# A change to a kernel

A Trainium2 kernel in raw Bass. Each change is traced through the code before it is run; then its result is given, and at the end why.

## The inputs

From the reference program:

~~~python
D_MODEL = 1024
BATCH = 1
SEQ = 512
DEPTH = 1
SSD_EXPAND = 2
SSD_D_INNER = SSD_EXPAND * D_MODEL
SSD_HEAD_DIM = 64
SSD_N_HEADS = SSD_D_INNER // SSD_HEAD_DIM
SSD_N_GROUPS = 4
SSD_HEADS_PER_GROUP = SSD_N_HEADS // SSD_N_GROUPS
SSD_D_STATE = 128
SSD_CONV_WIDTH = 4
SSD_CHUNK = 128
SSD_CONV_DIM = SSD_D_INNER + 2 * SSD_N_GROUPS * SSD_D_STATE
DT_MIN = 1e-3
DT_MAX = 1e-1
SC_WIDTH = D_MODEL
SC_CONV_WIDTH = 3
N_BRANCHES = 2
D_FF = 2816
FFN_CONV_WIDTH = 3
EPS = 1e-6
IN_SPLIT_SIZES = (SSD_D_INNER, SSD_CONV_DIM, SSD_N_HEADS,
                  SC_WIDTH, SC_WIDTH, SC_WIDTH, N_BRANCHES * D_MODEL)
D_IN_PROJ = sum(IN_SPLIT_SIZES)
HEAD_DIM = 64
MIX_WIDTH = D_MODEL
FOURIER_WIDTH = MIX_WIDTH // 2
ATTN_WIDTH = MIX_WIDTH - FOURIER_WIDTH
N_FOURIER_GROUPS = FOURIER_WIDTH // HEAD_DIM
N_SLOTS = ATTN_WIDTH // HEAD_DIM
DILATED_CONFIGS = ((128, 1), (512, 4), (2048, 16))
N_CFG = len(DILATED_CONFIGS)
N_ATTN_HEADS = N_SLOTS * N_CFG
NORM_EPS = 1e-6
def setup_inputs(seed=0):
    out = dict(first_inputs(seed))
    for name, value in second_inputs(seed + 1).items():
        if name != "x":
            out[name + "_2"] = value
    return out
def setup_inputs(seed=0):
    import zlib
    import numpy as np
    out = dict(_drawn_inputs(seed))
    spreads = {}
    factors = {'mix_post_g': 3.247,
     'ssd_conv_b': 8.0,
     'ssd_d': 4.335,
     'ssd_norm_g': 5.893,
     'ffn_pre_g': 2.853,
     'ffn_post_g': 3.795,
     'ffn_conv_b': 6.899,
     'norm_w_2': 6.819,
     'q_norm_w_2': 8.0,
     'k_norm_w_2': 8.0}
    for name, (base, spread) in spreads.items():
        noise = np.random.default_rng([zlib.crc32(name.encode()), seed]).standard_normal(out[name].shape)
        drawn = base * np.exp(spread * noise) if base else spread * noise
        out[name] = __import__('jax').numpy.asarray(drawn.astype(out[name].dtype))
    for name, factor in factors.items():
        out[name] = (out[name] * factor).astype(out[name].dtype)
    return out
~~~

## The kernel

This version passes the check below. Parts that the changes do not touch are left out, as marked.

~~~python
from contextlib import ExitStack
import numpy as np
import concourse.bass as bass
from concourse import mybir
ALU = mybir.AluOpType
ACT = mybir.ActivationFunctionType
AX = mybir.AxisListType
F32 = mybir.dt.float32
F32R = mybir.dt.float32r
P = 128
S = 512
NT = S // P
D = 1024
DB = D // P
KT = 8
UW = KT * P
EPS = 1e-6
SSD_HEADS, HEADS_G, GROUPS, HP, NSTATE = 32, 8, 4, 64, 128
FF_PAIRS = 2816 // P
CFG = 3
MASKED = -1e33
# ... lines 22 to 24 left out
U_MIX = U_NEXT + (GROUPS - 1) * N_GRP
N_MIX = 4 + 3 * DB
U_WO = U_MIX + N_MIX
U_UP = U_WO + DB
U_DOWN = U_UP + 2 * FF_PAIRS
U_ATT = U_DOWN + FF_PAIRS
N_ATT = 12
U_OUT = U_ATT + 4 * N_ATT
U_LAST = U_OUT + DB
UNITS = U_LAST + 1
R_UP = 1
R_ATT = R_UP + 2 * FF_PAIRS
E_GRP = 1
E_MIX = E_GRP + GROUPS * 6
E_UP = E_MIX + 3 * DB
E_ATT = E_UP + 2 * FF_PAIRS
E_OUT = E_ATT + 4 * N_ATT
UNIT_BANKS = (0, 1, 3)
# ... lines 43 to 49 stand in the diff
           ("ssd_g", 16), ("sc_w", DB * 3), ("ffn_w", 2 * FF_PAIRS * 4), ("qk_w", 24), ("dt_bias", 1),
           ("a_log", SSD_HEADS)]
COL = {}
_at = 0
for _n, _w in _widths:
# ... lines 55 to 57 left out
def build(nc, arrays):
    with ExitStack() as ctx:
        KB = 1024
        names = set()
        def at(name, offset, shape, dt=F32):
            assert name not in names
            names.add(name)
            n = 4
            for s in shape[1:]:
                n *= s
            assert BASE + offset + n <= 229344, (name, offset, n)
            return nc.alloc_sbuf_tensor_at(name, shape, dt, offset=BASE + offset)
        def area(offset, end):
# ... lines 71 to 93 left out
        w_hi = keep("w_hi", [P, 2, UW], F32R)
        w_lo = keep("w_lo", [P, 2, UW], F32R)
        H_AT = keep.end()
        h_hi = keep("h_hi", [P, DB, S], F32R)
        h_lo = keep("h_lo", [P, DB, S], F32R)
        FREE = keep.end()
# ... lines 100 to 122 left out
        ada_acc = at("ada_acc", FREE + 124 * KB, [P, D])
        g = area(FREE + 128 * KB + 128, FREE + 136 * KB + 256)
# ... lines 125 to 131 left out
        g = area(FREE + 32 * KB, FREE + 112 * KB)
# ... lines 133 to 136 left out
        hf = at("hf", FREE + 4 * KB, [P, 2, S])
        junk = at("junk", FREE, [P, D])
        g = area(FREE + 32 * KB, END)
        mix_hi = g("mix_hi", [P, DB, S], F32R)
        mix_lo = g("mix_lo", [P, DB, S], F32R)
        sc_hi = g("sc_hi", [P, DB, S], F32R)
        sc_lo = g("sc_lo", [P, DB, S], F32R)
        gts = g("gts", [P, 2, 3, S])
        mixf = g("mixf", [P, 2, S])
# ... lines 146 to 153 stand in the diff
        g = area(FREE + 16 * KB, GG_AT)
        fcv = g("fcv", [P, 4, S])
        af = g("af", [P, 2, S])
        act_hi = g("act_hi", [P, FF_PAIRS, S], F32R)
        act_lo = g("act_lo", [P, FF_PAIRS, S], F32R)
        g = area(FREE, END)
        yo_hi = g("yo_hi", [P, DB, S], F32R)
        yo_lo = g("yo_lo", [P, DB, S], F32R)
        dft = g("dft", [P, 2, NT, S // 2])
        bias = g("bias", [P, NT, 6 * P])
        wf = g("wf", [P, 4, 2 * P])
        qk = g("qk", [P, 2 * CFG, S])
        wfb = at("wfb", g.end(), [P, 4, P])
        dhd = at("dhd", g.end() + 2 * KB, [P, 2, P])
        vN = g("vN", [P, CFG, NT, P])
        sga = g("sga", [P, S])
        qk_next = g("qk_next", [P, 2 * CFG, S])
        vN_next = g("vN_next", [P, CFG, NT, P])
        sga_next = g("sga_next", [P, S])
        qsq = g("qsq", [P, S])
        qsq_hi = g("qsq_hi", [P, S], F32R)
        qsq_lo = g("qsq_lo", [P, S], F32R)
        head_r = g("head_r", [P, P], F32R)
        qrt = g("qrt", [P, 3, S])
# ... lines 178 to 187 left out
        x_res = at("x_res", H_AT, [P, NT, D])
        ps = ctx.enter_context(nc.psum_tensor("ps", [P, 8, S], F32))
        acs_dram = nc.dram_tensor("acs_dram", (SSD_HEADS, S), F32, kind="Internal").ap()
        x2_dram = nc.dram_tensor("x2_dram", (P, NT, D), F32, kind="Internal").ap()
        raw_landed = [sem(f"raw_landed{i}") for i in range(4)]
        split_hi = sem("split_hi")
        split_done = sem("split_done")
        units_done = sem("units_done")
        half_done = sem("half_done")
        evacuated = sem("evacuated")
# ... lines 198 to 244 left out
        mix_steps = sem("mix_steps")
# ... lines 246 to 251 left out
        n1, n2 = norm_sems(1), norm_sems(2)
# ... lines 253 to 255 left out
        ffn_taps = sem("ffn_taps")
# ... lines 257 to 259 left out
        x2_stored = sem("x2_stored")
        att_in = sem("att_in")
# ... lines 262 to 297 left out
        start_at_one = [group_root, chunk_steps, state_steps, mod_ready, gate_steps, biased,
                        pt_ready, decays, sc_steps, y_done, mix_steps, attended, ada_steps, units_done,
# ... lines 300 to 310 left out
            return t.rearrange("p (h c) -> p h c", h=HEADS_G)
        def permuted(t):
            return t.rearrange("p (r i) -> p i r", r=NT)
        def natural(t):
# ... lines 315 to 326 stand in the diff
            return isinstance(p, int) and p == 0
        block = ctx.enter_context(nc.Block())
        @block.sync
        def _(sp):
# ... lines 331 to 333 left out
            sp.dma_start(tab[:], arrays["table"]).then_inc(tab_in, 16)
            sp.dma_start(x_tok[:], arrays["x"]).then_inc(x_in, 16)
            for k in range(8):
                sp.dma_start(ada0[:, k], arrays["ada"][k]).then_inc(ada0_in[k], 16)
            for k in range(8):
                sp.wait_ge(ada0_steps, k + 1)
                sp.dma_start(ada0[:, k], arrays["ada"][8 + k]).then_inc(ada0_in[k], 16)
            for u in range(4):
                sp.dma_start(raw[:, u], arrays["stream"][u]).then_inc(raw_landed[u], 16)
            def stream(u, slot):
                sp.wait_ge(split_done, u - 3)
                src = arrays["stream"][bass.ds(u, 1)].rearrange("u p w -> (u p) w")
                sp.dma_start(raw[:, slot], src).then_inc(raw_landed[slot], 16)
            def load_ada(a, n):
                sp.wait_ge(ada_steps, 1 + 16 * a + max(n - 2, 0))
                src = arrays["ada"][bass.ds(16 + 8 * a + n // 2, 1)].rearrange("m p w -> (m p) w")
# ... lines 350 to 365 left out
            done = U_WO
# ... lines 367 to 369 left out
                    stream(done + 4 * i + s, (done + s) % 4)
            for u in range(done + 4 * loops, UNITS):
                stream(u, u % 4)
        @block.gpsimd
# ... lines 374 to 380 stand in the diff
                                            ALU.mult).then_inc(split_hi, 1)
                for hv in range(2):
                    w = slice(hv * S, (hv + 1) * S)
                    pool.wait_ge(split_hi, 2 * u + hv + 1)
# ... lines 385 to 408 stand in the diff
            def unit(u, slot, bank, free=None, x_hi=h_hi, x_lo=h_lo, k0=0, tiles=KT, at_k=0, start=True,
                     stop=True, last=True, signal=None, each=None):
                if at_k == 0:
                    pe.wait_ge(split_done, u + 1)
                if free is not None:
                    pe.wait_ge(*free)
                for k in range(tiles):
                    if each is not None:
                        pe.wait_ge(each[0], each[1] + each[2] * k)
                    w = slice((at_k + k) * P, (at_k + k + 1) * P)
                    nc.tensor.matmul(ps[:, bank], w_hi[:, slot, w], x_hi[:, k0 + k],
                                     start=start and k == 0, stop=False)
                    nc.tensor.matmul(ps[:, bank], w_hi[:, slot, w], x_lo[:, k0 + k], start=False, stop=False)
                    mm = nc.tensor.matmul(ps[:, bank], w_lo[:, slot, w], x_hi[:, k0 + k],
                                          start=False, stop=stop and k == tiles - 1)
                if signal is not None:
                    mm.then_inc(signal, 1)
                elif last:
                    mm.then_inc(units_done, 1)
            def tiles(u, slot, bank, x_hi, x_lo, at_, of, ready=False, free=None, start=False, signal=None):
                if ready:
                    pe.wait_ge(split_done, u + 1)
# ... lines 431 to 493 left out
            def group(g, first):
                def u_(s):
                    return U_GRP + s if first else U_NEXT + N_GRP * (g - 1) + s
                def conv(j):
                    bank = UNIT_BANKS[(j + 2) % 3 if first else j % 3]
# ... lines 499 to 522 left out
                def turn(c):
# ... lines 524 to 527 left out
                    cols = slice(c * P, (c + 1) * P)
# ... lines 529 to 540 left out
                def outputs(c):
# ... lines 542 to 545 left out
                    for h in range(HEADS_G):
                        rows, hc = slice(64 * (h % 2), 64 * (h % 2) + 64), slice(h * HP, (h + 1) * HP)
# ... lines 548 to 601 left out
            for i, part in enumerate(MIX_PARTS):
# ... lines 603 to 609 left out
                if i in (16, 25):
# ... lines 611 to 614 left out
                    for hv in range(2):
                        mm = nc.tensor.matmul(ps[:, 4 + hv], ones[:], dgc[:, m, hv * S:(hv + 1) * S], start=True,
# ... lines 617 to 623 left out
                    continue
                if part == (0, 2):
                    pe.wait_ge(sc_lo_ready, 2)
                sc = part[1] == 2
# ... lines 628 to 727 stand in the diff
                        mm = nc.tensor.matmul(out, dhd[:, m], wfb[:, b], start=True, stop=True)
                mm.then_inc(wf_sums, 1)
            def half(p, x):
                j = x // 2
                u = U_ATT + N_ATT * p + j
                if x % 2 == 0:
                    tiles(u, (U_ATT + j) % 2, (R_ATT + j) % 2, h_hi, h_lo, range(0, 4), range(0, 4),
                          ready=True, free=(evacuated, E_ATT + N_ATT * p + j - 1), start=True)
                    return
                tiles(u, (U_ATT + j) % 2, (R_ATT + j) % 2, h_hi, h_lo, range(4, 8), range(4, 8), signal=units_done)
                follow(p, j)
            def follow(p, j):
                if 1 <= j <= 6:
                    m = j - 1
                    pe.wait_ge(qsq_split, 6 * p + m + 1)
                    if m == 0:
                        pe.wait_ge(head_ready, 1)
                    if m:
                        pe.wait_ge(qk_root, 6 * p + m)
                    elif not is_first(p):
                        pe.wait_ge(yf_steps, 4 * p - 2)
                    nc.tensor.matmul(ps[:, 7], head_r[:], qsq_hi[:], start=True, stop=False)
                    nc.tensor.matmul(ps[:, 7], head_r[:], qsq_lo[:], start=False, stop=True).then_inc(qk_total, 1)
                if 7 <= j <= 9:
                    c = j - 7
                    pe.wait_ge(evacuated, E_ATT + N_ATT * p + 6 + c + 1)
                    if c:
                        pe.wait_ge(v_ready, 3 * p + c)
                    else:
                        pe.wait_ge(qk_root, 6 * p + 6)
                    for t in range(NT):
                        mm = nc.tensor.transpose(ps[:, 7, t * P:(t + 1) * P], vT[:, t * P:(t + 1) * P], ident)
                    mm.then_inc(v_turned, 1)
                if j >= 10:
                    m = j - 10
                    if m:
                        pe.wait_ge(fv_ready, 2 * p + 1)
                    else:
                        pe.wait_ge(v_ready, 3 * p + 3)
                        pe.wait_ge(wf_ready, 2)
                        pe.wait_ge(evacuated, E_ATT + N_ATT * p + 10)
                    for t in range(2 * m, 2 * m + 2):
                        mm = nc.tensor.matmul(ps[:, 7, (t % 2) * 256:(t % 2) * 256 + 256], ufT[:, t * P:(t + 1) * P],
                                              blocks(wf, p), start=True, stop=True)
                    mm.then_inc(fv_done, 1)
# ... lines 773 to 780 left out
            def scores(a, r):
# ... lines 782 to 786 left out
                for out_bank, at_, cfg, keys in ((0, 0, 0, slice(0, S)), (1, 0, 1, q), (1, P, 2, q)):
                    for h in range(2):
                        rows = slice(64 * h, 64 * h + 64)
                        width = S if cfg == 0 else P
                        mm = nc.tensor.matmul(ps[:, 2 + 2 * h + out_bank, at_:at_ + width], qk[rows, cfg, q],
                                              qk[rows, CFG + cfg, keys], start=True, stop=True)
# ... lines 793 to 804 left out
            def attend(a, r):
# ... lines 806 to 809 left out
                for m in range(6):
                    cfg, tile = (0, m) if m < 4 else (m - 3, r)
                    for h in range(2):
                        rows = slice(64 * h, 64 * h + 64)
                        mm = nc.tensor.matmul(ps[rows, 6, r * P:(r + 1) * P], vN[:, cfg, tile, rows],
# ... lines 815 to 824 stand in the diff
                for r in range(NT):
                    scores(a, r)
                    half(a + 1, 6 * r)
                    half(a + 1, 6 * r + 1)
# ... lines 829 to 837 left out
            def out_turn(n):
                pe.wait_ge(evacuated, E_OUT + n + 1)
# ... lines 840 to 847 left out
            def out_tiles(n, last):
                u, bank = U_OUT + n, (R_ATT + n) % 2
# ... lines 850 to 881 left out
            slot = U_LAST % 2
            for hv in range(2):
                w = slice(hv * S, (hv + 1) * S)
                for t in range(NT):
                    bank = 4 * hv + t
# ... lines 887 to 894 left out
        def _(act):
# ... lines 896 to 916 left out
            A(dtr[:, 0], ps[0:SSD_HEADS, 0], ACT.Identity,
              bias=tab[0:SSD_HEADS, COL["dt_bias"]:COL["dt_bias"] + 1]).then_inc(evacuated, 1)
            def group(g, first):
# ... lines 920 to 929 left out
                def bias_in(j):
# ... lines 931 to 933 left out
                    bank = ps[:, UNIT_BANKS[(j + 2) % 3 if first else j % 3]]
# ... lines 935 to 952 left out
                def decay(c):
# ... lines 954 to 956 left out
                    for h in range(HEADS_G):
                        A(dec[:, c % 3, h], abc[:, c % 3, h], ACT.Relu,
                          bias=acsN[:, c, bass.ds(HEADS_G * g + h, 1)], scale=-1.0)
# ... lines 960 to 1050 left out
            for i, part in enumerate(MIX_PARTS):
# ... lines 1052 to 1055 left out
                act.wait_ge(units_done, 1 + U_MIX + i + 1)
                if m == 0 and j >= 2:
                    act.wait_ge(mix_steps, 1 + 4 * (j - 2) + 3)
                A(gts[:, j % 2, m], ps[:, UNIT_BANKS[n_use % 3]],
                  ACT.Sigmoid if m < 2 else ACT.Copy).then_inc(evacuated, 1)
# ... lines 1061 to 1069 left out
                if i in (17, 26):
                    h = (17, 26).index(i)
                    act.wait_ge(gg_spread, h + 1)
                    A(halves(gg[:, h]), ps[:, 4:6], ACT.Copy).then_inc(gg_ready, 1)
            mix_his(DB - 1)
            act.wait_ge(mix_steps, 1 + 32)
            act.dma_start(xr[:], arrays["x_classes"]).then_inc(x2_in, 16)
            act.wait_ge(coef_ready, 3)
            A(small[:, 24:25], eps[:, 0:1], ACT.Sqrt)
            def norm(n, unit_no, then, scale, shift):
                def root(m, first, r):
                    act.wait_ge(n["squared"], m + 1)
                    A(small[:, first + 4 + r:first + 5 + r], small[:, first + r:first + 1 + r],
                      ACT.Sqrt, bias=eps[:, 0:1], scale=1.0 / D).then_inc(n["root"], 1)
                def product(r, m):
                    if r < NT - 1:
                        act.wait_ge(n["product"], r + 1)
                    else:
                        act.wait_ge(units_done, 1 + unit_no + 1)
                    A(halves(br[:, r]), banks_of(r), ACT.Square, accum_out=small[:, 8 + r:9 + r]).then_inc(n["squared"], 1)
                    root(m, 8, r)
                def residual(r, m):
                    act.wait_ge(n["added"], r + 1)
                    A(br[:, r], xr[:, r], ACT.Square, accum_out=small[:, 20 + r:21 + r]).then_inc(n["squared"], 1)
                    root(m, 20, r)
                def full(r):
                    act.wait_ge(n["turned"], r + 1)
                    if r >= 2:
                        act.wait_ge(n["lo"], 2 * (r - 2) + 2)
                    for b in range(4, DB):
# ... lines 1100 to 1127 stand in the diff
            def up_round(i):
                def tap_in(j):
                    act.wait_ge(units_done, 1 + U_UP + 4 * i + j + 1)
                    if not is_first(i):
                        act.wait_ge(ffn_steps, 4 * (i - 1) + 2 * (j // 2) + 1)
                    A(fcv[:, j], ps[:, j], ACT.Identity, bias=col("ffn_w", 16 * i + 4 * j + 3),
                      scale=col("ffn_w", 16 * i + 4 * j + 2)).then_inc(evacuated, 1)
                def silu(p):
                    act.wait_ge(ffn_taps, 16 * i + 8 * p + 4)
                    A(fcv[:, 2 * p], fcv[:, 2 * p], ACT.Silu).then_inc(ffn_silu, 1)
                def hi(p):
                    act.wait_ge(ffn_steps, 4 * i + 2 * p + 1)
                    A(blocks(act_hi, 2 * i + p), af[:, p], ACT.Copy).then_inc(act_hi_ready, 1)
# ... lines 1141 to 1144 left out
                hi(0)
                tap_in(3)
                silu(1)
                hi(1)
            up_round(0)
            with act.Fori(1, FF_PAIRS // 2) as i:
# ... lines 1151 to 1161 stand in the diff
                for m in range(2):
                    A(wf[:, 2 * m:2 * m + 2], ps[:, 2 + m].rearrange("p (b w) -> p b w", b=2),
# ... lines 1164 to 1170 stand in the diff
                        act.wait_ge(qk_total, 6 * p + j)
                    if j == 0 and not first:
                        act.wait_ge(qk_moved, p)
                    A(qk_next[:, j], bank, ACT.Copy)
                    A(qsq[:], bank, ACT.Square)
                    A(qsq_hi[:], bank, ACT.Square).then_inc(evacuated, 1)
                elif j < 9:
                    if not (first and j == 6):
                        act.wait_ge(v_turned, 3 * p + j - 6)
                    A(vT[:], bank, ACT.Copy).then_inc(evacuated, 1)
                elif j == 9:
                    if not first:
                        act.wait_ge(fv_done, 2 * p)
                    A(ufT[:], bank, ACT.Copy).then_inc(evacuated, 1)
                elif j == 10:
                    if not first:
                        act.wait_ge(yf_steps, 4 * p - 1)
                    A(sgf[:], bank, ACT.Silu).then_inc(evacuated, 1)
                else:
                    if not first:
                        act.wait_ge(gate_moved, p)
                    A(sga_next[:], bank, ACT.Silu).then_inc(evacuated, 1)
# ... lines 1193 to 1199 left out
                if 7 <= j <= 9:
# ... lines 1201 to 1204 left out
                    A(vN_next[:, c], ps[:, 7].rearrange("p (t w) -> p t w", t=NT), ACT.Copy).then_inc(v_ready, 1)
                if j >= 10:
# ... lines 1207 to 1210 left out
                    A(fv[:, 2 * m:2 * m + 2], ps[:, 7].rearrange("p (t w) -> p t w", t=2),
                      ACT.Copy).then_inc(fv_ready, 1)
            def move_v(p):
                act.wait_ge(v_ready, 3 * p + 3)
                if not is_first(p):
                    act.wait_ge(attended, 1 + 4 * p)
                A(vN[:], vN_next[:], ACT.Copy).then_inc(v_moved, 1)
            def exp(a, r, h):
                act.wait_ge(biased, 1 + 8 * a + 2 * r + h + 1)
                A(pr[:, h], pr[:, h], ACT.Exp, bias=stat[:, h, 0:1], scale=-1.0,
                  accum_out=stat[:, h, 1:2]).then_inc(exped, 1)
            def pt_out(a, r, h):
                act.wait_ge(p_turned, 1 + 8 * a + 2 * r + h + 1)
                act.wait_ge(attended, 1 + 4 * a + r)
                A(pt[:, h], ps[:, 4:6].rearrange("p b w -> p (b w)")[:, 0:6 * P], ACT.Copy).then_inc(pt_ready, 1)
            def scale_bias(r):
                A(bias[:, r], bias[:, r], ACT.Copy, scale=0.25).then_inc(bias_scaled, 1)
            def take_odd(a):
                act.wait_ge(ft_done, a + 1)
                A(todd[:], ps[:, 7, S // 2:S], ACT.Copy).then_inc(odd_ready, 1)
            def hi_fourier(a):
                act.wait_ge(yf_steps, 4 * a + 3)
                A(blocks(yo_hi, a), yf[:], ACT.Copy).then_inc(yf_hi_ready, 1)
# ... lines 1234 to 1244 stand in the diff
            act.wait_ge(att_in, 16 * 2)
            with act.Fori(0, 3) as a:
                for r in range(NT):
                    exp(a, r, 0)
# ... lines 1249 to 1261 left out
            act.wait_ge(units_done, 1 + U_OUT)
            for hv in range(2):
                cols = slice(hv * S, (hv + 1) * S)
                act.dma_start(x_res[:, :, cols], x2_dram[:, :, cols]).then_inc(x_res_in[hv], 16)
            def take_out(n):
                act.wait_ge(units_done, 1 + U_OUT + n + 1)
                if n >= 2:
                    act.wait_ge(out_turned, n - 1)
                A((ufT, sgf)[n % 2][:], ps[:, (R_ATT + n) % 2], ACT.Copy).then_inc(evacuated, 1)
# ... lines 1271 to 1287 left out
            for hv in range(2):
                for t in range(NT):
                    cols = slice(hv * S, (hv + 1) * S)
                    act.wait_ge(out_steps, 4 * hv + t + 1)
                    act.dma_start(out[:, t, cols], x_res[:, t, cols]).then_inc(out_stored, 16)
            act.wait_ge(out_stored, 16 * 8)
        @block.vector
        def _(dve):
            V = nc.vector
            TT, STT, TS = V.tensor_tensor, V.scalar_tensor_tensor, V.tensor_scalar
# ... lines 1298 to 1360 left out
            def ada_piece(a, n):
                k, hv = n // 2, n % 2
# ... lines 1363 to 1402 left out
            def group(g, first):
# ... lines 1404 to 1406 left out
                def taps(j):
                    dve.wait_ge(conv_biased, 6 * g + j + 1)
                    bank = UNIT_BANKS[(j + 2) % 3 if first else j % 3]
# ... lines 1410 to 1556 left out
            last = GROUPS - 1
# ... lines 1558 to 1568 left out
            def mix(j):
                at_ = 4 * j
# ... lines 1571 to 1575 left out
                TT(mixf[:, j % 2], gts[:, j % 2, 0], gts[:, j % 2, 2], ALU.add).then_inc(mix_steps, 1)
                dve.wait_ge(mix_hi_ready, j + 1)
                TT(permuted(mix_lo[:, j]), natural(mixf[:, j % 2]), permuted(mix_hi[:, j]).bitcast(F32),
                   ALU.subtract).then_inc(mix_steps, 1)
# ... lines 1580 to 1598 left out
            TT(coef[:, 3], mod[:, 40:48], col("f_post", 0, DB), ALU.mult).then_inc(coef_ready, 1)
# ... lines 1600 to 1603 left out
            def norm(n, m, scale, shift):
# ... lines 1605 to 1609 left out
                def residual(r, k):
                    inverse(k, 16, r)
                    STT(halves(br[:, r]), banks_of(r), small[:, 16 + r:17 + r], halves(gg[:, m]), ALU.mult,
                        ALU.mult).then_inc(n["scaled"], 1)
                    dve.wait_ge(n["scaled"], r + 1)
                    TT(xr[:, r], xr[:, r], br[:, r], ALU.add).then_inc(n["added"], 1)
                def rows(r, k):
                    inverse(k, 28, r)
                    TS(br[:, r], xr[:, r], small[:, 28 + r:29 + r], None, ALU.mult).then_inc(n["rows"], 1)
                def full(r):
                    dve.wait_ge(n["turned"], r + 1)
                    if r >= 2:
                        dve.wait_ge(n["lo"], 2 * (r - 2) + 2)
                    for b in range(4):
# ... lines 1624 to 1651 stand in the diff
            def up_round(i):
                for p in range(2):
                    for j in (2 * p, 2 * p + 1):
                        dve.wait_ge(evacuated, E_UP + 4 * i + j + 1)
                        for k, late in ((1, 1), (0, 2)):
                            if k == 0:
                                dve.wait_ge(ffn_taps, 16 * i + 4 * j + 2)
                            w = col("ffn_w", 16 * i + 4 * j + k)
                            same, before = slice(late * P, S), slice(0, S - late * P)
                            STT(fcv[:, j, same], ps[:, j, before], w, fcv[:, j, same], ALU.mult,
                                ALU.add).then_inc(ffn_taps, 1)
                            carried = fcv[:, j, 0:late * P].rearrange("p (r i) -> p r i", r=late)[:, :, 1:P]
                            past = ps[:, j, S - late * P:S].rearrange("p (r i) -> p r i", r=late)[:, :, 0:P - 1]
                            STT(carried, past, w, carried, ALU.mult, ALU.add).then_inc(ffn_taps, 1)
                    dve.wait_ge(ffn_taps, 16 * i + 8 * p + 8)
                    dve.wait_ge(ffn_silu, 2 * i + p + 1)
                    TT(af[:, p], fcv[:, 2 * p], fcv[:, 2 * p + 1], ALU.mult).then_inc(ffn_steps, 1)
                    dve.wait_ge(act_hi_ready, 2 * i + p + 1)
                    TT(blocks(act_lo, 2 * i + p), af[:, p], blocks(act_hi, 2 * i + p).bitcast(F32),
                       ALU.subtract).then_inc(ffn_steps, 1)
            up_round(0)
            with dve.Fori(1, FF_PAIRS // 2) as i:
# ... lines 1674 to 1681 left out
            def split_squares(p, j):
                dve.wait_ge(evacuated, E_ATT + N_ATT * p + j + 1)
                if not (is_first(p) and j == 0):
                    dve.wait_ge(qk_total, 6 * p + j)
                TT(qsq_lo[:], qsq[:], qsq_hi[:].bitcast(F32), ALU.subtract).then_inc(qsq_split, 1)
# ... lines 1687 to 1691 left out
            def move_gate(p):
                dve.wait_ge(evacuated, E_ATT + N_ATT * p + 12)
                V.tensor_copy(sga[:], sga_next[:]).then_inc(gate_moved, 1)
            def split_y(source, gate, y, steps, hi_ready, pair, at_block):
                TT(y[:], source, gate, ALU.mult).then_inc(steps, 1)
                dve.wait_ge(hi_ready, pair + 1)
                TT(blocks(yo_lo, at_block), y[:], blocks(yo_hi, at_block).bitcast(F32),
                   ALU.subtract).then_inc(steps, 1)
# ... lines 1700 to 1780 left out
            for m in range(8):
                hv, t = m // 4, m % 4
# ... lines 1783 to 1785 left out
def lay_out(i):
# ... lines 1787 to 1797 left out
    units = []
# ... lines 1799 to 1863 left out
    dft = np.stack([np.cos(early), np.sin(early)]).reshape(2, NT, P, S // 2).transpose(2, 0, 1, 3)
# ... lines 1865 to 1868 left out
    dist = np.full((P, NT, 6 * P), MASKED)
# ... lines 1870 to 1890 left out
def kernel(**inputs):
    import concourse.bacc as bacc
    from concourse.bass_utils import run_bass_kernel_spmd
    arrays = {k: np.ascontiguousarray(v) for k, v in lay_out(inputs).items()}
# ... lines 1895 to 1900 left out
~~~

## The check

Each version is built for the chip and then run in the instruction-level simulator with its race detector on. The run must end, and the outputs must be finite and agree with the reference within bounds. A version can fail by a data race, a semaphore race, a deadlock, NaN or inf, wrong values, a read of memory that it has not written, or a refusal by the build. The simulator fills memory that was never written with NaN and refuses most reads of bytes that still belong to an earlier tile.

## Change 1, to the kernel above

~~~diff
--- before.py
+++ after.py
@@ -43,7 +43,7 @@
 LAST_Y = "y"
 MIX_PARTS = ([(0, 0), (0, 1), (1, 0), (1, 1), (0, 2), (1, 2)] + [LAST_Y] * 4 +
              [(j, m) for j in range(2, DB) for m in range(3)])
-OUTER = 5
+OUTER, AHEAD = 5, 4
 OUT_TILES = (0, 1, 2, 4, 5, 6, 3)
 _widths = [("ident", P), ("causal", P), ("head_ones", P), ("c", DB), ("ada_b", 48), ("g_pre", DB),
            ("g_post", DB), ("f_pre", DB), ("f_post", DB), ("nw2", DB), ("conv", 24 * 5), ("d_skip", 16),
@@ -146,8 +146,11 @@
         xr = at("xr", FREE, [P, NT, D])
         br = at("br", FREE + 16 * KB, [P, NT, D])
         hn = at("hn", FREE + 96 * KB, [P, 2, D])
-        wx_hi = at("wx_hi", FREE + 72 * KB, [P, OUTER - 2, UW], F32R)
-        wx_lo = at("wx_lo", FREE + (72 + 4 * (OUTER - 2)) * KB, [P, OUTER - 2, UW], F32R)
+        def wide(stage, offsets):
+            return [(at(f"{stage}{o}_hi", FREE + o * KB, [P, UW], F32R),
+                     at(f"{stage}{o}_lo", FREE + (o + 4) * KB, [P, UW], F32R)) for o in offsets]
+        wide_o = wide("wo", (64, 72, 80, 88, 104, 112, 120))
+        wide_d = wide("wd", (116, 72, 80, 88, 32, 40, 48))
         dgc = at("dgc", FREE + 116 * KB, [P, 2, D])
         GG_AT = FREE + 128 * KB + 128
         gg = at("gg", GG_AT, [P, 2, D])
@@ -315,12 +318,23 @@
             return t.rearrange("p (i r) -> p i r", r=NT)
         def halves(t):
             return t.rearrange("p (h s) -> p h s", h=2)
-        def weights(slot):
-            if slot < 2:
-                return w_hi[:, slot], w_lo[:, slot]
-            return wx_hi[:, slot - 2], wx_lo[:, slot - 2]
-        def outer_slots(u):
-            return [2 + m for m in range(OUTER - 2)] + [(u + m) % 2 for m in (OUTER - 2, OUTER - 1)]
+        pair_slots = [(w_hi[:, i], w_lo[:, i]) for i in range(2)]
+        home = {U_WO + 1: (wide_o[5], U_WO - 1), U_WO + 2: (pair_slots[0], U_WO),
+                U_WO + 3: (wide_o[0], U_WO), U_WO + 4: (wide_o[1], U_WO), U_WO + 5: (wide_o[2], U_WO),
+                U_WO + 6: (wide_o[3], U_WO), U_WO + 7: (pair_slots[1], U_WO + 1),
+                U_UP: (wide_o[5], U_WO + 2), U_UP + 1: (wide_o[4], U_WO + 2), U_UP + 2: (wide_o[6], U_WO + 2),
+                U_UP + 3: (pair_slots[0], U_WO + 3), U_UP + 4: (pair_slots[1], U_UP),
+                U_DOWN + 14: (wide_d[0], U_DOWN + 12), U_DOWN + 15: (wide_d[3], U_DOWN + 12),
+                U_DOWN + 16: (wide_d[2], U_DOWN + 12), U_DOWN + 17: (wide_d[1], U_DOWN + 12),
+                U_DOWN + 18: (pair_slots[1], U_DOWN + 13), U_DOWN + 19: (pair_slots[0], U_DOWN + 14),
+                U_DOWN + 20: (wide_d[0], U_DOWN + 15), U_DOWN + 21: (wide_d[2], U_DOWN + 17),
+                U_ATT: (wide_d[4], U_DOWN + 12), U_ATT + 1: (wide_d[5], U_DOWN + 12),
+                U_ATT + 2: (wide_d[6], U_DOWN + 14), U_ATT + 3: (wide_d[3], U_DOWN + 16),
+                U_ATT + 4: (pair_slots[1], U_ATT), U_ATT + 5: (pair_slots[0], U_ATT)}
+        def home_of(u):
+            return home.get(u, (pair_slots[u % 2], u - 1))
+        def att_bank(p, j):
+            return (R_ATT + j) % 2 + (2 if is_first(p) and j in (2, 3) else 0)
         def banks_of(r):
             return ps[:, 2 * r:2 * r + 2]
         def is_first(p):
@@ -374,7 +388,7 @@
         def _(pool):
             def split(u, raw_slot, slot, landed):
                 pool.wait_ge(raw_landed[raw_slot], landed)
-                hi, lo = weights(slot)
+                hi, lo = slot
                 for hv in range(2):
                     w = slice(hv * S, (hv + 1) * S)
                     nc.gpsimd.tensor_scalar(hi[:, w], raw[:, raw_slot, w], 1.0, 1.0, ALU.mult,
@@ -385,24 +399,21 @@
                     ins = nc.gpsimd.tensor_tensor(lo[:, w], raw[:, raw_slot, w], hi[:, w].bitcast(F32),
                                                   ALU.subtract)
                 ins.then_inc(split_done, 1)
-            def slot_and_users(u):
-                for end, dead in ((U_UP, U_WO), (U_ATT, U_DOWN + 12)):
-                    m = u - (end - OUTER)
-                    if 0 <= m < OUTER - 2:
-                        return 2 + m, dead
-                    if OUTER - 2 <= m < OUTER:
-                        before = [v for v in range(end - OUTER - 2, end - OUTER) if v % 2 == u % 2][0]
-                        return u % 2, before + 1
-                return u % 2, u - 1
             pool.wait_ge(setup, 1)
-            split(0, 0, 0, 16)
-            split(1, 1, 1, 16)
+            split(0, 0, pair_slots[0], 16)
+            split(1, 1, pair_slots[1], 16)
             pool.wait_ge(row_stats, 4)
             pool.wait_ge(h_lo_ready, DB)
             nc.gpsimd.memset(ssd_acc[:], 0.0).then_inc(acc_cleared, 1)
             for u in range(2, UNITS):
-                slot, users = slot_and_users(u)
-                pool.wait_ge(units_done, 1 + users)
+                slot, dead = home_of(u)
+                pool.wait_ge(units_done, 1 + dead)
+                if u == U_UP + 1:
+                    pool.wait_ge(mix_steps, 1 + 4 * DB)
+                if u == U_UP + 4:
+                    pool.wait_ge(n1["lo"], DB)
+                if u == U_ATT + 4:
+                    pool.wait_ge(n2["lo"], DB)
                 split(u, u % 4, slot, 16 * (u // 4 + 1))
         @block.tensor
         def _(pe):
@@ -628,100 +639,96 @@
                 unit(u, u % 2, UNIT_BANKS[len(frees) % 3], frees[-3], sc_hi if sc else h_hi, sc_lo if sc else h_lo)
                 n_mix += 1
                 frees.append((evacuated, E_MIX + n_mix))
-            def by_class(u, slot, x_hi, x_lo, opens=None):
+            def by_class(u, x_hi, x_lo, opens=None):
                 pe.wait_ge(split_done, u + 1)
                 for r in (opens or range(NT)):
                     if opens and opens[r]:
                         pe.wait_ge(*opens[r])
-                    mm = one_class(r, slot, x_hi, x_lo, opens is not None, False)
+                    mm = one_class(r, u, x_hi, x_lo, opens is not None, False)
                 mm.then_inc(units_done, 1)
-            def one_class(r, slot, x_hi, x_lo, first, last):
+            def one_class(r, u, x_hi, x_lo, first, last):
                 q = slice(r * P, (r + 1) * P)
-                hi, lo = weights(slot)
+                hi, lo = home_of(u)[0]
                 for hv in range(2):
                     out, w = ps[:, 2 * r + hv], slice(hv * S, (hv + 1) * S)
                     nc.tensor.matmul(out, x_hi[:, q], hi[:, w], start=first, stop=False)
                     nc.tensor.matmul(out, x_hi[:, q], lo[:, w], start=False, stop=False)
                     mm = nc.tensor.matmul(out, x_lo[:, q], hi[:, w], start=False, stop=last)
                 return mm
-            def class_pass(r, u, operands, n, ms):
-                slots = outer_slots(u)
-                for m in ms:
-                    if r == 0:
-                        pe.wait_ge(split_done, u + m + 1)
-                    mm = one_class(r, slots[m], *operands[m], False, m == OUTER - 1)
-                    if r == NT - 1:
-                        mm.then_inc(units_done, 1)
-                    elif m == OUTER - 1:
-                        mm.then_inc(n["product"], 1)
             def turn_rows(n, r):
                 pe.wait_ge(n["rows"], r + 1)
                 for b in range(DB):
                     mm = nc.tensor.transpose(ps[:, 2 * r + b // 4, b % 4 * P:(b % 4 + 1) * P],
                                              br[:, r, b * P:(b + 1) * P], ident)
                 mm.then_inc(n["turned"], 1)
-            def two_classes(u, bank, pair, n):
-                if pair == 0:
+            def two_classes(u, bank, pair, n, ks=range(KT)):
+                if pair == 0 and ks[0] == 0:
                     pe.wait_ge(split_done, u + 1)
-                cols, slot = slice(2 * pair * P, 2 * (pair + 1) * P), u % 2
-                for k in range(KT):
+                cols = slice(2 * pair * P, 2 * (pair + 1) * P)
+                hi, lo = home_of(u)[0]
+                for k in ks:
                     if k % 4 == 0:
-                        pe.wait_ge(n["lo"], 4 * pair + 3 + k // 4)
+                        pe.wait_ge(n["lo"], ((3, 4), (6, 8))[pair][k // 4])
                     w = slice(k * P, (k + 1) * P)
-                    nc.tensor.matmul(ps[:, bank, cols], w_hi[:, slot, w], h_hi[:, k, cols],
+                    nc.tensor.matmul(ps[:, bank, cols], hi[:, w], h_hi[:, k, cols],
                                      start=(pair == 0 and k == 0), stop=False, skip_group_check=True)
-                    nc.tensor.matmul(ps[:, bank, cols], w_hi[:, slot, w], h_lo[:, k, cols], start=False, stop=False,
+                    nc.tensor.matmul(ps[:, bank, cols], hi[:, w], h_lo[:, k, cols], start=False, stop=False,
                                      skip_group_check=True)
-                    mm = nc.tensor.matmul(ps[:, bank, cols], w_lo[:, slot, w], h_hi[:, k, cols], start=False,
+                    mm = nc.tensor.matmul(ps[:, bank, cols], lo[:, w], h_hi[:, k, cols], start=False,
                                           stop=(k == KT - 1), skip_group_check=True)
-                if pair:
+                if pair and ks[-1] == KT - 1:
                     mm.then_inc(units_done, 1)
-            def across_norm(n, u, operands, units, banks):
-                every = range(OUTER)
-                class_pass(0, u, operands, n, every)
-                class_pass(1, u, operands, n, every)
-                class_pass(2, u, operands, n, every)
+            def across_norm(n, u, operands, units, banks, then):
+                def step(m, r):
+                    if r == 0:
+                        pe.wait_ge(split_done, u + m + 1)
+                    mm = one_class(r, u + m, *operands[m], False, m == OUTER - 1)
+                    if r == NT - 1:
+                        mm.then_inc(units_done, 1)
+                    elif m == OUTER - 1:
+                        mm.then_inc(n["product"], 1)
+                for m, r in ((0, 0), (1, 0), (2, 0), (3, 0), (0, 1), (1, 1), (4, 0), (2, 1), (3, 1), (4, 1)):
+                    step(m, r)
+                for m in range(4):
+                    step(m, 2)
                 turn_rows(n, 0)
-                class_pass(3, u, operands, n, range(3))
+                step(4, 2)
+                step(0, 3)
                 turn_rows(n, 1)
-                class_pass(3, u, operands, n, range(3, OUTER))
+                for m in range(1, OUTER):
+                    step(m, 3)
+                two_classes(units, banks[0], 0, n)
+                two_classes(units + 1, banks[1], 0, n)
                 turn_rows(n, 2)
-                two_classes(units[0], banks[0], 0, n)
-                two_classes(units[1], banks[1], 0, n)
+                two_classes(units + 2, banks[2], 0, n, range(4))
                 turn_rows(n, 3)
-                two_classes(units[0], banks[0], 1, n)
-                two_classes(units[1], banks[1], 1, n)
+                two_classes(units + 2, banks[2], 0, n, range(4, KT))
+                two_classes(units + 3, banks[3], 0, n)
+                for m in range(AHEAD):
+                    two_classes(units + m, banks[m], 1, n)
+                    then(m)
             for k in range(DB - OUTER):
                 pe.wait_ge(mix_steps, 1 + 4 * (k + 1))
                 if k == 0:
                     pe.wait_ge(gg_ready, 2)
-                if k == 0:
-                    by_class(U_WO, U_WO % 2, mix_hi[:, 0], mix_lo[:, 0],
-                             {3: None, 2: None, 1: (evacuated, E_UP), 0: None})
-                else:
-                    by_class(U_WO + k, (U_WO + k) % 2, mix_hi[:, k], mix_lo[:, k])
+                by_class(U_WO + k, mix_hi[:, k], mix_lo[:, k],
+                         {3: None, 2: None, 1: (evacuated, E_UP), 0: None} if k == 0 else None)
             pe.wait_ge(mix_steps, 1 + 4 * DB)
             across_norm(n1, U_WO + DB - OUTER, [(mix_hi[:, k], mix_lo[:, k]) for k in range(DB - OUTER, DB)],
-                        (U_UP, U_UP + 1), (0, 1))
-            for j in (2, 3):
-                unit(U_UP + j, (U_UP + j) % 2, j)
+                        U_UP, (0, 1, 2, 3), lambda m: None)
             with pe.Fori(1, FF_PAIRS // 2) as i:
                 for j in range(4):
                     unit(U_UP + 4 * i + j, (U_UP + j) % 2, j, (ffn_taps, 16 * (i - 1) + 4 * j + 4))
             pe.wait_ge(n1["lo"], DB)
             for k in range(FF_PAIRS - OUTER):
                 pe.wait_ge(ffn_steps, 2 * k + 2)
-                if k == 0:
-                    by_class(U_DOWN, U_DOWN % 2, act_hi[:, 0], act_lo[:, 0],
-                             {2: None, 3: None, 0: (ffn_taps, 8 * FF_PAIRS - 8), 1: (ffn_taps, 8 * FF_PAIRS)})
-                else:
-                    by_class(U_DOWN + k, (U_DOWN + k) % 2, act_hi[:, k], act_lo[:, k])
+                by_class(U_DOWN + k, act_hi[:, k], act_lo[:, k],
+                         {2: None, 3: None, 0: (ffn_taps, 8 * FF_PAIRS - 8), 1: (ffn_taps, 8 * FF_PAIRS)}
+                         if k == 0 else None)
             pe.wait_ge(ffn_steps, 2 * FF_PAIRS)
-            across_norm(n2, U_DOWN + FF_PAIRS - OUTER,
-                        [(act_hi[:, k], act_lo[:, k]) for k in range(FF_PAIRS - OUTER, FF_PAIRS)],
-                        (U_ATT, U_ATT + 1), (R_ATT % 2, (R_ATT + 1) % 2))
             def head_transforms():
                 pe.wait_ge(wf_in, 16 * 2)
+                pe.wait_ge(evacuated, E_ATT + 4)
                 for b in range(4):
                     for m in range(2):
                         out = ps[:, 2 + b // 2, (b % 2) * 256 + m * P:(b % 2) * 256 + (m + 1) * P]
@@ -815,10 +822,12 @@
                                               pt[:, h, m * P:(m + 1) * P], start=(r == 0 and m == 0),
                                               stop=(m == 5), skip_group_check=True)
                 mm.then_inc(attended, 1)
-            follow(0, 1)
-            for x in range(4, 2 * N_ATT):
+            across_norm(n2, U_DOWN + FF_PAIRS - OUTER,
+                        [(act_hi[:, k], act_lo[:, k]) for k in range(FF_PAIRS - OUTER, FF_PAIRS)],
+                        U_ATT, [att_bank(0, j) for j in range(AHEAD)], lambda j: follow(0, j))
+            for x in range(8, 2 * N_ATT):
                 half(0, x)
-                if x == 7:
+                if x == 9:
                     head_transforms()
             pe.wait_ge(att_in, 16 * 2)
             with pe.Fori(0, 3) as a:
@@ -1100,28 +1109,31 @@
                         ins = A(hn[:, r % 2, b * P:(b + 1) * P], ps[:, 2 * r + 1, (b - 4) * P:(b - 3) * P],
                                 ACT.Identity, scale=scale(b), **shift(b))
                     ins.then_inc(n["full_act"], 1)
-                def hi(r):
-                    for hv in range(2):
-                        act.wait_ge(n["full_act" if hv else "full_dve"], r + 1)
-                        A(h_hi[:, 4 * hv:4 * hv + 4, r * P:(r + 1) * P],
-                          hn[:, r % 2, hv * S:(hv + 1) * S].rearrange("p (b i) -> p b i", b=4),
-                          ACT.Copy).then_inc(n["hi"], 1)
+                def hi(r, hv):
+                    act.wait_ge(n["full_act" if hv else "full_dve"], r + 1)
+                    A(h_hi[:, 4 * hv:4 * hv + 4, r * P:(r + 1) * P],
+                      hn[:, r % 2, hv * S:(hv + 1) * S].rearrange("p (b i) -> p b i", b=4),
+                      ACT.Copy).then_inc(n["hi"], 1)
                 product(0, 0)
-                residual(0, 1)
-                product(1, 2)
+                product(1, 1)
+                residual(0, 2)
                 residual(1, 3)
+                full(0)
+                hi(0, 0)
+                hi(0, 1)
                 product(2, 4)
-                full(0)
-                hi(0)
-                residual(2, 5)
                 full(1)
-                hi(1)
-                product(3, 6)
+                hi(1, 0)
+                hi(1, 1)
+                product(3, 5)
+                residual(2, 6)
+                residual(3, 7)
                 full(2)
-                hi(2)
-                residual(3, 7)
                 full(3)
-                hi(3)
+                hi(2, 0)
+                hi(3, 0)
+                hi(2, 1)
+                hi(3, 1)
                 then()
             norm(n1, U_WO + DB - 1, lambda: None, lambda b: coef[:, 2, b:b + 1],
                  lambda b: {"bias": mod[:, 24 + b:25 + b]})
@@ -1151,11 +1163,10 @@
                 up_round(i)
             A(small[:, 31:32], eps[:, 0:1], ACT.Sqrt)
             def loads():
+                act.dma_start(x2_dram, xr[:]).then_inc(x2_stored, 16)
+                act.wait_ge(n2["lo"], DB)
                 act.dma_start(wfb[:], arrays["w_fourier"]).then_inc(wf_in, 16)
                 act.dma_start(dhd[:], arrays["dft_head"]).then_inc(wf_in, 16)
-                act.dma_start(x2_dram, xr[:]).then_inc(x2_stored, 16)
-                act.dma_start(dft[:], arrays["dft"]).then_inc(att_in, 16)
-                act.dma_start(bias[:], arrays["dist"]).then_inc(att_in, 16)
             norm(n2, U_DOWN + FF_PAIRS - 1, loads, lambda b: col("nw2", b), lambda b: {})
             def take_head_transforms():
                 act.wait_ge(wf_sums, 1)
@@ -1164,7 +1175,7 @@
                       ACT.Copy).then_inc(wf_ready, 1)
             def take(p, j):
                 act.wait_ge(units_done, 1 + U_ATT + N_ATT * p + j + 1)
-                bank = ps[:, (R_ATT + j) % 2]
+                bank = ps[:, att_bank(p, j)]
                 first = is_first(p)
                 if j < 6:
                     if not (first and j == 0):
@@ -1234,11 +1245,13 @@
             def hi_attention(a):
                 act.wait_ge(ya_steps, 1 + 2 * a + 1)
                 A(blocks(yo_hi, 4 + a), ya[:], ACT.Copy).then_inc(ya_hi_ready, 1)
-            act.wait_ge(n2["lo"], DB)
             A(head_r[:], head_ones, ACT.Copy).then_inc(head_ready, 1)
             for j in range(N_ATT):
                 take(0, j)
                 if j == 4:
+                    act.dma_start(dft[:], arrays["dft"]).then_inc(att_in, 16)
+                    act.dma_start(bias[:], arrays["dist"]).then_inc(att_in, 16)
+                if j == 5:
                     take_head_transforms()
             act.wait_ge(x2_stored, 16)
             move_v(0)
@@ -1624,28 +1637,31 @@
                         ins = TS(hn[:, r % 2, b * P:(b + 1) * P], ps[:, 2 * r, b * P:(b + 1) * P], scale(b), shift(b),
                                  ALU.mult, *((ALU.add,) if shift(b) is not None else ()))
                     ins.then_inc(n["full_dve"], 1)
-                def lo(r):
-                    for hv in range(2):
-                        dve.wait_ge(n["hi"], 2 * r + hv + 1)
-                        at_ = (slice(None), slice(4 * hv, 4 * hv + 4), slice(r * P, (r + 1) * P))
-                        TT(h_lo[at_], hn[:, r % 2, hv * S:(hv + 1) * S].rearrange("p (b i) -> p b i", b=4),
-                           h_hi[at_].bitcast(F32), ALU.subtract).then_inc(n["lo"], 1)
+                def lo(r, hv, hi_no):
+                    dve.wait_ge(n["hi"], hi_no)
+                    at_ = (slice(None), slice(4 * hv, 4 * hv + 4), slice(r * P, (r + 1) * P))
+                    TT(h_lo[at_], hn[:, r % 2, hv * S:(hv + 1) * S].rearrange("p (b i) -> p b i", b=4),
+                       h_hi[at_].bitcast(F32), ALU.subtract).then_inc(n["lo"], 1)
                 residual(0, 0)
-                rows(0, 1)
-                residual(1, 2)
+                residual(1, 1)
+                rows(0, 2)
                 rows(1, 3)
+                full(0)
+                lo(0, 0, 1)
+                lo(0, 1, 2)
+                full(1)
+                lo(1, 0, 3)
+                lo(1, 1, 4)
                 residual(2, 4)
-                full(0)
-                lo(0)
-                rows(2, 5)
-                full(1)
-                lo(1)
-                residual(3, 6)
+                residual(3, 5)
+                rows(2, 6)
+                rows(3, 7)
                 full(2)
-                lo(2)
-                rows(3, 7)
                 full(3)
-                lo(3)
+                lo(2, 0, 5)
+                lo(3, 0, 6)
+                lo(2, 1, 7)
+                lo(3, 1, 8)
             dve.wait_ge(x2_in, 16)
             dve.wait_ge(gg_ready, 2)
             norm(n1, 0, lambda b: coef[:, 2, b:b + 1], lambda b: mod[:, 24 + b:25 + b])
~~~

### Trace

1. The diff by hunk.
- `AHEAD = 4` is added.
- `wx_hi/wx_lo` give way to seven 8 KB pairs `wide_o` and seven `wide_d` at FREE offsets.
- `home`, `home_of`, `att_bank` replace `weights` and `outer_slots`.
- Pool's `split` takes a pair, waits `units_done >= 1 + dead`, and has three extra waits.
- The PE functions read `home_of(u)`; `across_norm` interleaves and runs four units ahead, in banks 0..3.
- The separate `unit(U_UP+2/3)` go; `half(0,x)` starts at 8; `head_transforms` moves to x == 9 with a new wait.
- ACT and DVE norm orders change, and the load DMAs move.

2. Constants. DB = 8, OUTER = 5, FF_PAIRS = 22. U_UP = U_WO+8, U_DOWN = U_UP+44, U_ATT = U_DOWN+22. The outer units are U_WO+3..7 and U_DOWN+17..21.

3. Space of `wide_o`, relative to FREE in KB: 64-72, 72-80, 80-88, 88-96, 104-112, 112-120, 120-128. hn is 96-104, br 16-32, xr 0-16. gg starts at 128 KB+128. Mix buffers start at 32: mix_hi 32-48, mix_lo 48-64, sc_hi 64-80, sc_lo 80-96, gts 96-108, mixf 108-112. dgc is 116-124, ada_acc 124-128. The names `wo64_hi` and so on are distinct, and 128 KB stays below gg.

4. Who is dead when `wide_o` is written? `wo112` for U_WO+1 waits for units_done of U_WO-1 complete, the last mix unit. It covers 112-120, thus half of dgc's 116-124. dgc is read by the ones-matmuls at i = 16, 25, before the last mix unit in PE order, and matmuls complete in order. So that closes. wo64..88 (U_WO+3..6, dead U_WO) cover sc_hi/sc_lo, read by the sc mix units; all are before U_WO. DVE/ACT writers of sc precede those reads. It closes.

5. wo104 (U_UP+1) covers 104-112: gts tail and mixf. Its extra wait `mix_steps, 1 + 4 * DB` means all mix steps are done, including the mix_lo subtraction that reads mixf. ACT's `mix_his` reads mixf too, but the DVE step waits `mix_hi_ready, j + 1` first. wo120 (U_UP+2), 120-128, covers dgc's tail and ada_acc; ada_acc is used for the modulations, needed by `coef_ready` and gg. Does anything still write ada_acc at that time? gg_ready 2 was waited on by PE before U_WO, and dead is U_WO+2. The modulation for the ffn (mod 24-32, 40-48) comes from ada; coef 3 uses mod[:,40:48] on DVE, as printed. The ada code is left out; it sits before or within mix, and mix_steps 33 was met earlier in Pool's program order (U_UP+1). It closes as far as is visible.

6. Slot reuse against `dead` for U_WO. Default home is pair_slots[u%2], dead u-1: U_WO waits for the unit U_WO-1, and goes to parity p0 = U_WO%2. What is that parity? U_MIX = U_NEXT + 3*N_GRP, with U_NEXT in a left-out line. N_MIX = 28, even. `tiles(u, (U_ATT + j) % 2 ...)` gives no value. The up loop uses `(U_UP + j) % 2` and U_UP has U_WO's parity; U_DOWN and U_ATT too. `home[U_WO+2]` = slot 0 dead U_WO and `home[U_WO+7]` = slot 1 dead U_WO+1.
- If U_WO is even: U_WO is in slot 0, so U_WO+2 into slot 0 after U_WO is right. Slot 1's last user is U_WO-1, complete.
- If odd: U_WO is in slot 1, and slot 0's last is U_WO-1. Safe as well, since U_WO+7 waits for U_WO+1.

7. Up the chain: U_UP in wo112, dead U_WO+2 (U_WO+1 was its user). U_UP+3 in slot 0, dead U_WO+3; its user U_WO+2 is by then complete. U_UP+4 in slot 1, dead U_UP; last user U_WO+7, complete before. U_UP+5 defaults to pair_slots[(U_UP+5)%2], dead U_UP+4, with the loop reading `(U_UP + j) % 2` for U_UP+4i+j. For U_UP+4 the loop reads slot (U_UP)%2.

8. That needs slot 1 = U_UP%2, so U_UP must be odd. Then U_UP+4 is slot 1 and U_UP+5 is slot 0, whose user was U_UP+3: dead U_UP+4 covers it. Is U_UP odd? Check with the attention homes: `U_ATT+4: pair_slots[1]`, `U_ATT+5: pair_slots[0]`, and `half` reads `(U_ATT + j) % 2`; again odd. U_DOWN+18 slot 1, +19 slot 0 as well. Independent evidence: UNITS comments fix nothing more. Unit counts: one dt unit at 0, then U_GRP = 1 plausibly; GROUPS groups. If N_GRP covers all groups equally, U_WO = 1 + 4*N_GRP + 28, odd. The line is left out, but the removed `by_class` used `U_WO % 2`, and the homes agree only with odd.

9. Down homes with odd U_DOWN. U_DOWN+12 is slot 1, +13 slot 0 (dead +12, holder +11). +14 is wd116, dead +12; +15 wd88, +16 wd80, +17 wd72, dead +12. +18 in slot 1 dead +13: user +12 done. +19 in slot 0 dead +14: user +13 done. +20 in wd116 dead +15: user +14 done. +21 in wd80 dead +17: user +16 done. U_ATT in wd32, U_ATT+1 in wd40, dead +12; U_ATT+2 in wd48 dead +14; U_ATT+3 in wd88 dead +16: user +15 done. U_ATT+4 slot 1 dead U_ATT: user +18 done.

10. What do wd regions overwrite? The FFN area starts at 16: fcv 16-24, af 24-28, act_hi 28-72, act_lo 72-116, then wd116 at 116-124, below GG. wd32..48 covers act_hi 32-56: pairs (32-28)/2 = 2 to 13. wd32-40 holds pairs 2..5, wd40 pairs 6..9, both dead after +12. wd48 covers pairs 10..13; dead +14. act_lo: wd72 pairs 0..3, wd80 4..7, wd88 8..11, dead +12. All read. br 16-32 overlaps fcv, af, and act pairs 0,1: used after. hn 96-104 overlaps act_lo pairs 12..15; outer pairs 17..21 are act_lo 106-116, act_hi 62-72. hn is untouched by wides. wo120 ends at 128.

11. Does the FFN write act before wide_o is read? act_hi spans 28-72 and act_lo 72-116, overlapping wo64 (pair 18), wo104, and so on. ACT's up_round waits for units; last wide readers are U_UP..U_UP+2 in wo112, wo104, wo120. wo104 holds pairs 16..19 of act_lo; written in round 8, after U_UP+1. fcv 16-24 is written by tap_in(0) after U_UP is done, which follows all br reads by transposes of row 3. Good. hn reads: act_lo pairs 12+ written in late rounds.

12. Pool order deadlock. Pool is serial. U_UP+4 waits `n1["lo"], DB`; lo is eight increments over r, hv, and needs only PE to reach `turn_rows(3)`. PE before that needs U_UP, +1, +2. Those splits precede. U_UP+3 split before +4 as well. raw: `stream(u)` waits split_done u-3, fine. U_UP+1 waits mix_steps 33, which DVE's mix steps reach. Why is n1 lo waited: br/xr? slot 1 needs no more. Harmless.

13. PE and banks in `across_norm`. Row r uses banks 2r, 2r+1. Order: step(4,0) after (1,1): `n["product"]` 1; step(4,1) gives 2; step(4,2) 3; step(4,3) is units_done. turn_rows(0) comes after (3,2): writes banks 0,1, waits n rows 1. ACT: product(0,0), product(1,1) waits product 2, met before. DVE rows(0,2): needs root no. 2, whose ACT residual(0,2) needs added 1 from residual(0,0). DVE residual(1,1) needs product(1). No PE dependence beyond step(4,1). No cycle.

14. The units: two_classes(units, bank 0, pair 0) waits lo 3 for k = 0. Lo order: (0,0)=1, (0,1)=2, (1,0)=3, (1,1)=4. lo 3 covers hv 0 of rows 0,1; 4 covers k 4..7. Bank 0 at that time: the turned row 0 has been read by full(0) before lo. Bank 1: full_act. lo(0,1) waits hi 2, hi(0,1) waits full_act 1. Good. Bank 1 for units+1 likewise. units+2 in bank 2: turned row 1 low, read by full(1): lo 3 implies full_dve 2; bank 3: lo 4 implies full_act 2, and units+3 k=0 waits only lo 3, but it follows units+2 k=4, which waited 4. Closed.

15. turn_rows(2) writes banks 4,5 after product(2) and residual(2) via rows 3. Rows count: rows(2,6) is the third. DVE residual(2,4) waits product 2's root 5 = `product(2, 4)`. ACT reaches product(2,4) after hi(0,0) and hi(0,1), which wait full_dve 1 and full_act 1. DVE full(0) waits turned 1: PE did turn 0. full(1) on DVE: turned 2 needs step(0,3), turn_rows(1). ACT product(2,4) waits product 3: step(4,2), before. ACT product(3,5) waits units_done of the last outer unit, before two_classes. DVE residual(3,5) follows: root 6. ACT residual(2,6) waits added 3. Numbers match: DVE rows 6,7 against ACT residual 6,7.

16. The `n["lo"]` guard in full: r=2 waits lo 2, met; r=3 waits lo 4. DVE full(3) waits 2*1+2 = 4. hn slot r%2: row 2 in slot 0, row 3 in slot 1. Hi order: hi(2,0)=5, hi(3,0)=6, hi(2,1)=7, hi(3,1)=8; lo waits 5,6,7,8. Pair 1 waits (6, 8): k<4 needs lo(2,0), lo(3,0), i.e. 6. Right. ACT full(2) overwrites hn after lo 2. Right.

17. turn_rows(3) waits rows 4, placed after two_classes(units+2, k 0..3), which needs U_UP+2's split. Pool has done that: its `dead` is U_WO+2. For the second norm the `dead` of U_ATT+2 is U_DOWN+14; of U_ATT+3 +16. Fine. The bits: pair 0 with start clears bank 0; pair 1 columns 256-511 then overwrite where bits are clear. Units' start in banks 2 and 3 in partial halves: `start=(pair == 0 and k == 0)`. ks range(4,8) has k=4, no start. Good; banks 0-7 are distinct from turned rows 2,3 (4..7).

18. After: units_done order. U_UP+m increments at pair 1 in order m. Then `tap_in(2)` waits for U_UP+3. Fori i=1, U_UP+4 in bank 0 waits ffn_taps 4. Fine.
ACT's up_round writes fcv over br rows 0,1: br reads done. ACT up_round tap_in(0) runs after hi(3,1).

19. Second norm's banks: att_bank(0,j): R_ATT = 45, odd, so 1, 0, 3, 2. Bank clearance for two_classes: first unit in bank 1 waits lo 3 only. Bank 1 holds turned row 0's upper half, read by full_act(0); lo 3 follows lo 2, hence hi(0,1). Closed. Third bank 3: lo 3 waited then 4; its start write at k=0 needs only lo 3 — but the earlier units' k=4 waited lo 4. Closed.

20. `then(m)` = follow(0, j): j=0 none; j=1: waits qsq_split 1, head_ready, writes bank 7. ACT must `take(0,0)`; before it, `loads()` waits n2 lo 8, then issues DMAs. Turned row 3 in bank 7 is read before hi(3,1)/lo 8. follow(0,1) follows two_classes(units+1, pair 1), which waited lo 8. follow(0,2): qsq_split 2 needs take 1, and take 1 needs qk_total 1 (follow 1) with units_done U_ATT+1. follow(0,3): m=2, qk_root 2. No cycle. DVE split_squares(0,1) needs evacuated +2 and qk_total 1. Good.

21. half(0,8): j=4, bank 1, free `(evacuated, E_ATT + 3)`: needs U_ATT's bank 1 read, evacuated ≥ E_ATT+1. j=5 bank 0: E_ATT+4. Good. Slots: U_ATT+4 slot 1 and (U_ATT+4)%2 = 1. follow(0,4) at x=9, then head_transforms: writes banks 2,3 after `evacuated, E_ATT + 4`, take(0,3) (bank 2) and take(0,2) (bank 3) done. ACT evacuated for take 4 waits qk_total 4, from follow(0,4) at x=9. take_head_transforms at j==5 waits wf_sums: after take(0,5), which needs unit 5 done at x=11 and follow(0,5). PE after head_transforms goes on. Nothing in x=10,11 uses banks 2,3 or wf. wf is needed at j=10.

22. Pool and U_ATT+4: waits n2 lo 8, reached by ACT/DVE with U_ATT..U_ATT+3 split already. No cycle.

23. DMA overwrites. yo_hi/yo_lo are FREE+0..32; dft 32-48; bias 48-60; wf 60-68; qk 68-80; wfb from 80, 2 KB, dhd 82-83; vN onward unadvanced by `at`, so vN at 80-86, sga 86-88, qk_next 88-100, vN_next 100-106, sga_next 106-108, qsq 108-110, qsq_hi, qsq_lo 110-114, head_r 114-114.5, qrt 114.5-120.5.

24. Live wides then: U_ATT in 32-40, +1 in 40-48, +2 in 48-56, +3 in wd88 = 88-96. qk_next[0] is written at 88-90 by take(0,0), `A(qk_next[:, j], bank, ACT.Copy)`. take(0,0) waits units_done of U_ATT only. U_ATT+3 occupies hi 88-92, lo 92-96, and PE reads it in `two_classes(units + 3, banks[3], 1, n)` after then(2), i.e. after follow(0,2), which itself waits qsq_split 2, after take(0,0) and take(0,1). So the overwrite of hi by qk_next[0] (88-90) and [1] (90-92) would happen before the read, surely, if these offsets hold. FREE+88 holds only if `g` has no padding and GG sequence is as printed.

25. Recheck the sums. From 0: yo_hi 8*512*4 = 16 KB, yo_lo 32, dft 2*4*256*4 = 8 KB, not 16: 40. bias 4*768*4 = 12: 52. wf 4*256*4 = 4: 56. qk 6*2 = 12: 68. wfb at 68-70, dhd 70-71. vN 3*4*128*4 = 6: 74. sga 76. qk_next 76-88. vN_next 88-94. sga_next 96. qsq 96-98, qsq_hi 100, qsq_lo 102, head_r 102.5, qrt 108.5.

26. So step 24 is corrected: wd88 meets vN_next and sga_next, written from follow(0,7) on, far after. qk_next 76-88 meets wd72 (U_DOWN+17) and wd80 (U_DOWN+21), dead. qsq 96-102 meets hn, whose last read is lo 8; take(0,0) waits units_done of U_ATT, whose pair 1 waited lo 8. head_r at 102-102.5 is hn's slot 1 tail: `act.wait_ge(n2["lo"], DB)` now sits in loads(). qrt 102.5-108.5 also hits act_lo 106-108.5, pair 17, read by step(0,·), complete. wfb, dhd 68-71 meet act_hi pairs 20,21 (68-72), read in step(3/4,3); loads waits lo 8, long after. dft 32-40 and bias 40-52 meet wd32, wd40, wd48; they go out after take(0,4), which waits U_ATT+4 done, after all. wf 52-56 meets wd48's lo, written after take 5. sga 74, vN fine.

27. x2 store: xr 0-16 is read by DMA issued in loads() before the lo wait; DVE's last xr write, residual(3), is implied by turned 4. ACT waits x2_stored before move_v and yo writes come later. Issue order on ACT alone does not matter here. `wf_in` 32 is waited by PE, and `att_in` as before.

28. Operand legality: pair slices `w_hi[:, i]` are [P, UW] views as before. `nc.tensor` reads `hi[:, w]`. Semaphore values are monotone, and each of the norm's `n` semaphores has one incrementing engine. n full_dve waits in hi use r+1, in order. Nothing open.

29. Forecast. The riskiest new access is the PE read of U_ATT+3 from wd88 while ACT fills qk_next; the offset total 88 KB closes it. Next is `home`, which needs U_WO odd, and that line is not printed. No fault is found; a pass is expected, with the parity and the left-out ada lines as the remaining doubt.

Verdict before the run: it passes the check (chance of passing: 77 in 100).

### Result

The version passed the check. It also gave the right result on a Trainium2 chip.

## Why change 1 passed

A near version read memory that it had not written, or went out of bounds:

~~~text
RuntimeError: Attempt to read data for sbuf tensor wd72_lo_121 (id: 78) accessed memory that's potentially conflicting with
  - qk_next_146 (line 69, 
~~~

From that version to this one:

~~~diff
--- before.py
+++ after.py
@@ -167,9 +167,9 @@
         wf = g("wf", [P, 4, 2 * P])
         qk = g("qk", [P, 2 * CFG, S])
+        wfb = at("wfb", g.end(), [P, 4, P])
+        dhd = at("dhd", g.end() + 2 * KB, [P, 2, P])
         vN = g("vN", [P, CFG, NT, P])
         sga = g("sga", [P, S])
         qk_next = g("qk_next", [P, 2 * CFG, S])
-        wfb = at("wfb", g.end(), [P, 4, P])
-        dhd = at("dhd", g.end() + 2 * KB, [P, 2, P])
         vN_next = g("vN_next", [P, CFG, NT, P])
         sga_next = g("sga_next", [P, S])
@@ -325,10 +325,10 @@
                 U_UP: (wide_o[5], U_WO + 2), U_UP + 1: (wide_o[4], U_WO + 2), U_UP + 2: (wide_o[6], U_WO + 2),
                 U_UP + 3: (pair_slots[0], U_WO + 3), U_UP + 4: (pair_slots[1], U_UP),
-                U_DOWN + 14: (wide_d[0], U_DOWN + 12), U_DOWN + 15: (wide_d[1], U_DOWN + 12),
-                U_DOWN + 16: (wide_d[2], U_DOWN + 12), U_DOWN + 17: (wide_d[3], U_DOWN + 12),
+                U_DOWN + 14: (wide_d[0], U_DOWN + 12), U_DOWN + 15: (wide_d[3], U_DOWN + 12),
+                U_DOWN + 16: (wide_d[2], U_DOWN + 12), U_DOWN + 17: (wide_d[1], U_DOWN + 12),
                 U_DOWN + 18: (pair_slots[1], U_DOWN + 13), U_DOWN + 19: (pair_slots[0], U_DOWN + 14),
                 U_DOWN + 20: (wide_d[0], U_DOWN + 15), U_DOWN + 21: (wide_d[2], U_DOWN + 17),
                 U_ATT: (wide_d[4], U_DOWN + 12), U_ATT + 1: (wide_d[5], U_DOWN + 12),
-                U_ATT + 2: (wide_d[6], U_DOWN + 14), U_ATT + 3: (wide_d[1], U_DOWN + 16),
+                U_ATT + 2: (wide_d[6], U_DOWN + 14), U_ATT + 3: (wide_d[3], U_DOWN + 16),
                 U_ATT + 4: (pair_slots[1], U_ATT), U_ATT + 5: (pair_slots[0], U_ATT)}
         def home_of(u):
~~~

The tightest place is `U_ATT + 3: (wide_d[3], U_DOWN + 16)`. That pair fills 88 to 96 KB from FREE. By the printed shapes, if `area` packs without gaps, `qk_next` fills 76 to 88 KB, so the two only touch.

The near version put U_ATT+3 in `wide_d[1]`, whose `wd72_lo` half is 76 to 80 KB. Those are `qk_next[:, 0]` and `qk_next[:, 1]`, which is the pair the message names. `take(0, 0)` and `take(0, 1)` write them, and `follow(0, 2)` waits `qsq_split` 2, so both writes come before `two_classes(units + 3, ..., 1, n)` reads the weights. No late wait could help: the order itself was wrong.

Exchanging U_ATT+3 and its forerunner with U_DOWN+17 leaves in `wd72` only a unit finished before any attention unit ends. The 88 to 96 KB then belong to `vN_next` and `sga_next`, first filled after PE has left U_ATT+3.

The other hunk clears that space too. `wfb` after `qk_next` would lie at 88 to 90 KB and `dhd` at 90 to 91 KB, loaded in `loads()` once `n2["lo"]` is 8, while U_ATT+3 may still be in use (inferred, not run). They now lie at 68 to 71 KB. The deciding rule, that a read must not meet bytes another tensor has overwritten, is the message's.

The trace in hindsight. The forecast was right. Steps 25 and 26 decided it: `qk_next` ends at 88 KB, where U_ATT+3 begins.

Step 23 is false: "dft 32-48" is 32 to 40 KB (2·4·256·4 bytes) and `wf`, given 8 KB there, is 4 KB (4·256·4 bytes), so the step's later offsets fall too, "qk_next 88-100" being 76 to 88. Step 24's overwrite rested on them; step 25 corrected both. Step 26 is false in "act_lo 106-108.5, pair 17": pair 17 ends at 108, so pair 18 is touched as well; it is also dead. Step 13's "root no. 2" is the third increment.

Steps 4 and 6 misread `dead`. `units_done` starts at one, and ACT waits `1 + u + 1` for unit u, so `1 + dead` means that the units up to dead - 1 are finished. U_WO+1 therefore waits for U_WO-2, not for U_WO-1; that unit still follows the ones-matmuls at i = 25, so the conclusion on `dgc` stands. U_WO likewise waits for U_WO-2. Step 6's even case is false: U_WO+2 would be split into slot 0 while U_WO could still be read there, so the odd parity is needed.

Step 17's "banks 0-7" should be banks 0 to 3. In step 18, `tap_in(2)` waits for unit U_UP+2, not for U_UP+3.

Step 8's odd parity rested on left-out unit counts, and step 4 on left-out mix lines and step 5 on left-out ada lines. The run settles these for the simulator; the chip's right result stands beside it. Step 26's "vN fine" gave no order.

To carry over. When weights for units run ahead are parked in a finished stage's space, add up the next stage's offsets in bytes and compare each parked unit's last read with the first write of the buffer over it.
